# A change to a kernel

A Trainium2 kernel in raw Bass. Each change is traced through the code before it is run; then its result is given, and at the end why.

## The inputs

From the reference program:

~~~python
D_MODEL = 1024
BATCH = 1
SEQ = 1024
DEPTH = 2
N_A = DEPTH // 2
N_B = DEPTH - N_A
RET_HEADS = 4
RET_QK_DIM = D_MODEL // RET_HEADS
RET_V_DIM = 2 * D_MODEL // RET_HEADS
RET_CHUNK = 128
ROPE_BASE = 10000.0
RET_IN_WIDTH = 2 * RET_HEADS * RET_QK_DIM + 2 * RET_HEADS * RET_V_DIM
FOX_HEADS = 16
FOX_HEAD_DIM = D_MODEL // FOX_HEADS
Q_BLOCK = 128
FORGET_BIAS_CENTER = 2.0
D_FF = 4 * D_MODEL
EPS = 1e-6
MAX_POS_OFFSET = 4096
kernel_name = "yoco_retention_forgetting_attention_adaln"
_drawn_inputs = setup_inputs
def setup_inputs(seed: int = 0) -> dict:
    key = jax.random.key(seed)
    ks = jax.random.split(key, 24)
    f32 = jnp.float32
    D = D_MODEL
    def w(k, shape, fan_in, s=1.0):
        return jax.random.normal(k, shape, f32) * (s * fan_in ** -0.5)
    def gain(k, shape):
        return 1.0 + 0.02 * jax.random.normal(k, shape, f32)
    x = jax.random.normal(ks[0], (BATCH, SEQ, D), f32)
    c = jax.random.normal(ks[1], (BATCH, D), f32)
    offset = jax.random.randint(ks[2], (BATCH, 1), 0, MAX_POS_OFFSET, dtype=jnp.int32)
    positions = offset + jnp.arange(SEQ, dtype=jnp.int32)[None, :]
    return {
        "x": x,
        "c": c,
        "positions": positions,
        "norm_mix_gain": gain(ks[3], (DEPTH, D)),
        "norm_mlp_gain": gain(ks[4], (DEPTH, D)),
        "w_ada": w(ks[5], (DEPTH, D, 6 * D), D, 0.5),
        "b_ada": 0.02 * jax.random.normal(ks[6], (DEPTH, 6 * D), f32),
        "w_mlp_in": w(ks[7], (DEPTH, D, D_FF), D),
        "w_mlp_out": w(ks[8], (DEPTH, D_FF, D), D_FF),
        "ret_w_in": w(ks[9], (N_A, D, RET_IN_WIDTH), D),
        "ret_norm_gain": gain(ks[10], (N_A, RET_HEADS, RET_V_DIM)),
        "ret_w_out": w(ks[11], (N_A, RET_HEADS * RET_V_DIM, D), RET_HEADS * RET_V_DIM),
        "kv_norm_gain": gain(ks[12], (D,)),
        "kv_w_ada": w(ks[13], (D, 2 * D), D, 0.5),
        "kv_b_ada": 0.02 * jax.random.normal(ks[14], (2 * D,), f32),
        "kv_w": w(ks[15], (D, 2 * D + FOX_HEADS), D),
        "forget_bias": FORGET_BIAS_CENTER + 0.1 * jax.random.normal(ks[16], (FOX_HEADS,), f32),
        "k_norm_gain": gain(ks[17], (FOX_HEAD_DIM,)),
        "fox_w_in": w(ks[18], (N_B, D, 2 * D), D),
        "q_norm_gain": gain(ks[19], (N_B, FOX_HEAD_DIM)),
        "fox_w_out": w(ks[20], (N_B, D, D), D),
    }
def setup_inputs(seed=0):
    import zlib
    import numpy as np
    out = dict(_drawn_inputs(seed))
    spreads = {}
    factors = {'norm_mix_gain': 7.494,
     'norm_mlp_gain': 4.746,
     'ret_norm_gain': 8.0,
     'kv_norm_gain': 31.413,
     'kv_b_ada': 8.0,
     'forget_bias': 8.0,
     'k_norm_gain': 32.922,
     'q_norm_gain': 32.906}
    for name, (base, spread) in spreads.items():
        noise = np.random.default_rng([zlib.crc32(name.encode()), seed]).standard_normal(out[name].shape)
        drawn = base * np.exp(spread * noise) if base else spread * noise
        out[name] = __import__('jax').numpy.asarray(drawn.astype(out[name].dtype))
    for name, factor in factors.items():
        out[name] = (out[name] * factor).astype(out[name].dtype)
    return out
~~~

## The kernel

This version passes the check below. Parts that the changes do not touch are left out, as marked.

~~~python
from contextlib import ExitStack
import numpy as np
import concourse.bass as bass
from concourse import mybir
ALU = mybir.AluOpType
ACT = mybir.ActivationFunctionType
AX = mybir.AxisListType
F32 = mybir.dt.float32
F32R = mybir.dt.float32r
BF16 = mybir.dt.bfloat16
I32 = mybir.dt.int32
P = 128
D = 1024
S = 1024
KT = D // P
HALF = 512
# ... lines 17 to 24 left out
W_QK, W_V = 0, 8
W_RET = 16
W_MLP0 = 24
W_FK, W_FV = 28, 32
W_FQ, W_OG = 36, 40
W_FOX = 44
W_MLP1 = 48
A_QK, A_V, A_MLP0 = 8, 24, 56
A_FK, A_FF, A_FV, A_FQ, A_OG, A_MLP1, A_OUT = 60, 68, 69, 85, 93, 101, 105
# ... lines 34 to 36 left out
Z_RET, Z_MLP0, Z_FOX, Z_MLP1 = 0, 32, 36, 52
ZR_MLP1 = 36
# ... lines 39 to 44 stand in the diff
    def add(self, ins):
        ins.then_inc(self.sem, 1)
# ... lines 47 to 50 left out
    def loop(self, i, per, ahead=0):
# ... lines 52 to 57 left out
def build(nc, x, vec_a, vec_b, forget_bias, positions, w_ada, kv_w_ada, w_mlp_in, w_mlp_out, ret_w_in,
          ret_w_out, kv_w, fox_w_in, fox_w_out, ret_decay, out):
    with ExitStack() as ctx:
# ... lines 61 to 101 left out
        (misc,), (sq_high,), (q1_first, k1_first) = region(
            20 * 1024, [("misc", [P, 5, S], F32)], [("sq_high", [P, 2, S], F32R)], [("q1_first", [P, S], F32R), ("k1_first", [P, S], F32R)])
        (low_tiles,), (xb_hi, xb_lo) = region(
            8 * 1024, [("low_tiles", [P, 2, S], F32)], [("xb_hi", [P, S], F32R), ("xb_lo", [P, S], F32R)])
# ... lines 106 to 114 left out
        c_act = sb("c_act", [P, KT])
        lane_sum = sb("lane_sum", [P, P])
        ada_lanes = sb("ada_lanes", [P, 32])
# ... lines 118 to 127 left out
        rows_a, rows_b = low_tiles[0:112, 1, 0:P], low_tiles[0:67, 1, P:2 * P]
        wf_raw = low_tiles[:, 1, 2 * P:3 * P].rearrange("p (k n) -> p k n", n=FOX_HEADS)
        relu_out = low_tiles[:]
        t_stage = misc[:, 0:4, :].rearrange("p a (b n) -> p (a b) n", n=HALF)
        p_copy = low_tiles[:].rearrange("p a (b n) -> p (a b) n", n=HALF)
# ... lines 133 to 138 stand in the diff
        y_ret = misc[:, 0:2, :].rearrange("p a (b n) -> p (a b) n", n=HALF)
        y_sq = misc[:, 2, :].rearrange("p (b n) -> p b n", n=HALF)
        z_ret = misc[:, 3, :].rearrange("p (b n) -> p b n", n=HALF)
        rstd_ret = misc[:, 4, 0:HALF]
# ... lines 143 to 151 left out
        f_hi_row, f_lo_row, plus_row = (misc[0:FOX_HEADS, n, :] for n in (1, 0, 2))
        minus_row = low_tiles[0:FOX_HEADS, 1, :]
        MIX0_G, MLP_G, KV_G, RET_G, C_AT, KG, QG, FREQ = 0, 16, 32, 40, 56, 64, 65, 66
        ps = ctx.enter_context(nc.psum_tensor("ps", [P, 4, 2, HALF], F32))
# ... lines 156 to 161 stand in the diff
            return slice(hf * HALF, (hf + 1) * HALF)
        def h_item(b, pos):
# ... lines 164 to 194 left out
        ada_loaded = [sem(f"ada_loaded{i}") for i in range(2)]
# ... lines 196 to 204 left out
        ada_acc_done, ada_ps_done, ada_read = sem("ada_acc_done"), sem("ada_ps_done"), sem("ada_read")
        ada_turned = sem("ada_turned")
        angle_ready, c_trig_done = sem("angle_ready"), sem("c_trig_done")
        rot_done = sem("rot_done")
        hsq_ready, hsum_full = sem("hsq_ready"), sem("hsum_full")
        hsq_high_done, hsq_low_done = sem("hsq_high_done"), sem("hsq_low_done")
        hvar_ready, hrstd_done = sem("hvar_ready"), sem("hrstd_done")
# ... lines 212 to 223 left out
        f_log_hi, f_sum_lo, f_saved = sem("f_log_hi"), sem("f_sum_lo"), sem("f_saved")
        qk_hi_done, qk_lo_done = sem("qk_hi_done"), sem("qk_lo_done")
        qk_hi_saved = [sem(f"qk_hi_saved{i}") for i in range(2)]
# ... lines 227 to 231 left out
        s_full, s_read, max_split_done, max_loaded = (
# ... lines 233 to 255 left out
        HF0 = 4
# ... lines 257 to 298 left out
        V_ORDER, FV_ORDER = (0, 1, 2, 3, 4, 5, 6, 7), (2, 3, 4, 5, 6, 7, 0, 1)
# ... lines 300 to 304 left out
        FIRST_SRC = (1, 2, 4, 1, 2, 4)
# ... lines 306 to 323 left out
        for n, (b, i) in enumerate(P_OF):
# ... lines 325 to 327 left out
            for m in range(4):
                for at in ADDS[i]:
                    before = tile_adds.get((at, m), 0)
# ... lines 331 to 363 left out
        def split_part(t, first, count, n=HALF):
# ... lines 365 to 370 left out
        def in_batch(q, b, rows=sum_rows):
            raw = (lambda: raw_part(q, 0, 0, 8), lambda: rows(0, 2), lambda: rows(2, 2),
# ... lines 373 to 429 left out
        def _(sp):
# ... lines 431 to 433 left out
            def load_pair(p, slot, src, first=False):
                if not first:
                    sp.wait_ge(lo_done, p - 1)
                dst = w_raw[:, slot, :].rearrange("p (k m) -> p k m", k=src.shape[1])
                sp.dma_start(dst, src).then_inc(w_loaded[slot], 16)
            def in_pair(w, col):
                return in_w(w)[:, :, bass.ds(col, 256)]
            def out_pair(w, row, j):
                rows = w[bass.ds(row, 512), :].rearrange("(k p) n -> p k n", p=P)
# ... lines 443 to 455 stand in the diff
                        col = w * D + g * 256
                        sp.dma_start(slabs[g][:, w, 4 * x:4 * x + 4, :], in_w(w_ada[0])[:, 4 * x:4 * x + 4, col:col + 256])\
# ... lines 458 to 465 left out
            load_slab(2)
            sp.wait_ge(a_full, 7)
# ... lines 468 to 494 stand in the diff
                else:
                    sp.wait_ge(split_lo_done, in_split(0, q - 2, 3))
                dst = w_raw[:, q % 2, :].rearrange("p (k m) -> p k m", k=KT)
# ... lines 498 to 518 stand in the diff
                sp.dma_start(xT[quarter(n // 2, n % 2)], x_quarter(n // 2, n % 2)).then_inc(x_moved[n], 16)
            with sp.Fori(1, RET_HEADS) as h:
                for j in range(2):
                    load_pair(h * 2 + (W_RET + j), j, out_pair(ret_w_out, h * 512, j))
            def mlp_loads(base, layer, d_end):
# ... lines 524 to 528 left out
                def load_in(q):
# ... lines 530 to 534 left out
                    sp.dma_start(dst, in_pair(w_mlp_in[layer], 512 + 256 * q)).then_inc(in_loaded[q % 2], 16)
# ... lines 536 to 546 left out
                def load_a(b, n, parts=(0, 1)):
                    kh, mh, kp = SLABS[b], n // 2, n % 2
                    row, each = (0, 16)[b] * P, kh // 2
                    src = w_mlp_out[layer][row:row + 2 * kh * P, mh * HALF:mh * HALF + HALF]
                    src = src.rearrange("(k two p) n -> two p k n", two=2, p=P)[kp]
                    for x in parts:
                        dst = blk_a[n][:, x * each * HALF:(x + 1) * each * HALF].rearrange("p (k n) -> p k n", n=HALF)
                        sp.dma_start(dst, src[:, x * each:x * each + each, :]).then_inc(blk_a_loaded[n][x], 16)
# ... lines 555 to 583 left out
                load_pair(base + 2, 0, out_pair(w_mlp_out[layer], 28 * P, 0))
                load_pair(base + 3, 1, out_pair(w_mlp_out[layer], 28 * P, 1), first=True)
            mlp_loads(W_MLP0, 0, D_MLP0)
            sp.dma_start(wf_raw, in_w(kv_w)[:, :, 2 * D:2 * D + FOX_HEADS]).then_inc(small_loaded, 16)
# ... lines 588 to 599 stand in the diff
                    row = fox_tiles(h)[2][68 + n:69 + n, :].bitcast(F32)
                    sp.dma_start(row, max_rows[8 * n:8 * n + 8, :]).then_inc(max_loaded, 16)
            for g in range(2):
                for j in range(2):
                    load_pair(g * 2 + (W_FOX + j), j, out_pair(fox_w_out, g * 512, j))
                for h in range(9) if g == 0 else range(9, FOX_HEADS):
                    if h == 0:
                        sp.wait_ge(h_part_free, 1)
                        for dst, src in head_parts(1)[:4]:
                            sp.dma_start(dst, src).then_inc(second_qk_loaded, 16)
# ... lines 610 to 619 left out
        def _(pool):
# ... lines 621 to 626 left out
            for m in (ident, ident_b):
                if m is ident_b:
                    for t in range(3, 8):
                        pool.dma_start(xin[t], x[t * P:(t + 1) * P, :]).then_inc(stage_dma[t], 16)
                    pool.dma_start(misc[:, 4, :].bitcast(I32), positions.partition_broadcast(P)).then_inc(pos_loaded, 16)
# ... lines 632 to 649 left out
            def sum_squares(a):
                for hf in range(2):
                    squares_before, sums_before = 16 * a - 8 + 8 * hf, 13 * (a - 1) + 7 * hf
                    for k in range(1, 8 - hf):
# ... lines 654 to 656 left out
                        before = squared[:, 0, half(hf)] if k == 1 else rstd[:, half(hf)]
# ... lines 658 to 716 left out
            def mlp(layer):
                def load_b(e):
                    n = prod_of[e]
                    b, i = P_OF[n]
                    src, before, _ = src_of[e]
# ... lines 722 to 820 left out
            def prep(p, slot, first=False):
                act.wait_ge(w_loaded[slot], (p // 2) * 16 + 16 if isinstance(p, int) else p * 8 + (16 - 8 * slot))
                if not first:
                    act.wait_ge(w_begun, p)
                nc.scalar.activation(w_hi[:, slot, :], w_raw[:, slot, :], ACT.Copy).then_inc(hi_done, 1)
# ... lines 826 to 1291 left out
        def _(dve):
            step = Tally(dve_step)
            TT, TS, STT = nc.vector.tensor_tensor, nc.vector.tensor_scalar, nc.vector.scalar_tensor_tensor
            def chain(ins):
                step.add(ins)
                dve.wait_ge(dve_step, step.now())
            def prep(p, slot):
# ... lines 1299 to 1323 stand in the diff
                ins.then_inc(ada_read, 1)
            def modulation(b, scale_at, gain_at):
                STT(out=mod[:, b, :], in0=ada[:, scale_at:scale_at + KT], scalar=1.0,
                    in1=vec[:, gain_at:gain_at + KT], op0=ALU.add, op1=ALU.mult).then_inc(mod_done, 1)
                dve.wait_ge(mod_done, b + 4)
            def scaled(b, pos):
# ... lines 1330 to 1332 left out
                STT(out=h_temp(b, pos), in0=xT[:, k, half(hf)], scalar=mod[:, b, k:k + 1], in1=rstd[:, half(hf)],
                    op0=ALU.mult, op1=ALU.mult).then_inc(xn_ready, 1)
# ... lines 1335 to 1339 left out
            def normed(b, first, last):
                for pos in range(first, last):
                    scaled(b, pos)
                    if pos > first:
                        h_low(b, pos - 1)
                h_low(b, last - 1)
# ... lines 1346 to 1375 left out
            def part(g, x):
# ... lines 1377 to 1380 left out
                for k in range(4 * x, 4 * x + 4):
                    raw = slabs[g][:, :, k, :]
# ... lines 1383 to 1387 left out
                    ins = STT(out=ada_part, in0=raw, scalar=c_act[:, k:k + 1], in1=ada_part, op0=ALU.mult, op1=ALU.add)
# ... lines 1389 to 1392 left out
            def first_columns(g):
# ... lines 1394 to 1396 left out
                ins = TT(both(ada), mod_ps(g)[:, 0:4].rearrange("p (w k) -> p w k", k=2), both(bias_a), ALU.add)
# ... lines 1398 to 1441 left out
            chain(TS(turns, angle, 1 / TWO_PI, MAGIC, ALU.mult, ALU.add))
            chain(TS(posf, turns, MAGIC, None, ALU.subtract))
            for c in (c1, c2, c3):
                chain(STT(out=angle, in0=posf, scalar=-c, in1=angle, op0=ALU.mult, op1=ALU.add))
# ... lines 1446 to 1457 stand in the diff
                chain(TT(t2, x2, sinT[:], ALU.mult))
                step.add(TT(x1, x1, cosT[:], ALU.mult))
                chain(TT(x2, x2, cosT[:], ALU.mult))
                step.add(TT(x1, x1, t2, ALU.subtract))
                TT(x2, x2, t1, ALU.add).then_inc(rot_done, 1)
# ... lines 1463 to 1498 stand in the diff
                minus = (quarter(0, 0), quarter(0, 0), quarter(1, 0), quarter(1, 1))[i]
                at = quarter(*plus)
# ... lines 1501 to 1510 left out
            def gate_t_low(i):
                raw, hi, lo = gate_t_tiles(i)
                dve.wait_ge(split_hi_done, t_split(0, i))
                TT(lo, raw, hi.bitcast(F32), ALU.subtract).then_inc(split_lo_done, 1)
# ... lines 1515 to 1526 left out
            def gate_low(q, b):
                raw, hi, lo = in_batch(q, b, gate_sum_rows)
                dve.wait_ge(split_hi_done, in_split(0, q, b))
                TT(lo, raw, hi.bitcast(F32), ALU.subtract).then_inc(split_lo_done, 1)
            def gate_add(q, n):
# ... lines 1532 to 1535 left out
                    dve.wait_ge(stage_dma[T_SLOT + 1 - n], T_G + 16 * q)
# ... lines 1537 to 1558 stand in the diff
            gate_t_low(2)
# ... lines 1560 to 1590 stand in the diff
                STT(out=x_half, in0=bank[ring[q % 4]], scalar=ada[:, gate + q % 8:gate + q % 8 + 1],
                    in1=x_half, op0=ALU.mult, op1=ALU.add).then_inc(d_free, 1)
            def next_input(a, b, first, d_end, gate, ring, next_pair, scale_at, gain_at):
# ... lines 1594 to 1622 left out
                h_low(b, 6)
# ... lines 1624 to 1630 stand in the diff
                if first:
# ... lines 1632 to 1635 left out
                def scores(c):
                    dve.wait_ge(score_full, h * 4 + (c + 1))
                    TT(rs[:, c % 2, :], bank[4 + c % 2][:, 0:384], decay[:, 0:384], ALU.mult).then_inc(score_done, 1)
# ... lines 1639 to 1647 left out
                def state(c, d):
                    dve.wait_ge(kv_full, h * 6 + (2 * c + d + 1))
                    STT(out=ret_state[:, d, :], in0=ret_state[:, d, :], scalar=chunk_decay[:], in1=bank[6 + d],
                        op0=ALU.mult, op1=ALU.add).then_inc(state_done, 1)
                def z(hf, v):
# ... lines 1653 to 1658 left out
                    STT(out=z_ret[:, v % 2, :], in0=y_ret[:, v, :], scalar=gain_now[:, v:v + 1],
                        in1=rg[:, v, cols], op0=ALU.mult, op1=ALU.mult).then_inc(y_used, 1)
                    dve.wait_ge(y_used, h * 8 + (4 * hf + v + 1))
                    dve.wait_ge(yrstd_done, h * 2 + (hf + 1))
                    TT(z_ret[:, v % 2, :], z_ret[:, v % 2, :], rstd_ret, ALU.mult).then_inc(z_ready, 1)
# ... lines 1664 to 1669 left out
                def add_squares(hf, v):
# ... lines 1671 to 1673 left out
                    before = y_sq[:, 0, :] if v == 1 else y_acc
# ... lines 1675 to 1725 left out
            def mlp(layer, w_base, a_base, z_base, ready_base, gate):
                def square(s, j, out):
                    dve.wait_ge(a_free, s * 4 + (a_base + j + 1))
                    src = relu_out[:, j % 2, :]
                    if len(out.shape) == 3:
                        src = src.rearrange("p (b n) -> p b n", n=HALF)
# ... lines 1732 to 1743 left out
                def token_sums(i):
# ... lines 1745 to 1751 left out
                    for k in range(4) if i else ():
                        if i == 2:
                            t3 = xT[:, k, half(1)]
                            dve.wait_ge(in_sum_done, t_summed(layer + 1, 1))
                            ins = STT(out=t3, in0=xT[:, 4 + k, half(1)], scalar=shift_diff[:, k:k + 1], in1=t3,
# ... lines 1757 to 1924 left out
            def head_norms(trips, w_base, a_base, u_base, gain_at, tiles_free, between=None, begun=False):
# ... lines 1926 to 1929 left out
                def low(u, j):
                    dve.wait_ge(qk_hi_done, u + (j + 1))
                    TT(stage[:, j, :], stage[:, j, :], qk_hi[:, j % 2, :].bitcast(F32), ALU.subtract)\
                        .then_inc(qk_lo_done, 1)
# ... lines 1934 to 1960 left out
            def forget_weights_low():
                nc.vector.memset(wf[:].bitcast(F32), 0.0).then_inc(wf_zero_lo, 1)
                dve.wait_ge(wf_hi_done, 1)
# ... lines 1964 to 1975 stand in the diff
            STT(out=f_soft, in0=f_val, scalar=-1.0, in1=f_val, op0=ALU.mult, op1=ALU.max).then_inc(f_sum_lo, 1)
            nc.vector.memset(f_one, 1.0)
            dve.wait_ge(f_log_hi, 2)
            chain(STT(out=f_soft, in0=f_val, scalar=0.0, in1=f_soft, op0=ALU.min, op1=ALU.subtract))
            nc.vector.tensor_tensor_scan(f_val, f_one, f_soft, 0.0, ALU.mult, ALU.add).then_inc(f_sum_lo, 1)
# ... lines 1981 to 1988 left out
            def row_max(h, t):
# ... lines 1990 to 1992 left out
                if h == 0:
                    nc.vector.tensor_reduce(neg_max[:, i:i + 1], tile[:, 0:w], AX.X, ALU.max, negate=True)\
                        .then_inc(s_read, 1)
                else:
                    nc.vector.tensor_tensor_reduce(out=tile[:, 0:w], in0=tile[:, 0:w], in1=row_mask[:, S - w:S],
                                                   scale=-1.0, scalar=3e38, op0=ALU.add, op1=ALU.min,
                                                   accum_out=neg_max[:, i:i + 1]).then_inc(s_read, 1)
            def split_max(h):
                dve.wait_ge(s_read, h * 9 + 8)
# ... lines 2002 to 2004 left out
            def copy_max(h):
                dve.wait_ge(s_full, h * 9 + 9)
                nc.vector.tensor_copy(max_rows, score_pair(h, 8)[0:16, 0:P]).then_inc(s_read, 1)
            def y_gate(h, n):
# ... lines 2009 to 2014 left out
                TT(y_fox[mine, cols], bank[6 + n][mine, :], log_sum[sums, n, :], ALU.mult).then_inc(y_read, 1)
# ... lines 2016 to 2018 left out
                TT(y_fox[mine, cols], y_fox[mine, cols], fog[mine, cols], ALU.mult).then_inc(y_gated, 1)
            def z_low(pr, n):
                cols = slice(HALF * n, HALF * (n + 1))
                dve.wait_ge(z_hi_done, Z_FOX + pr * 2 + n + 1)
                TT(z_lo[:, pr % 4, cols], y_fox[:, cols], z_hi[:, pr % 4, cols].bitcast(F32), ALU.subtract)\
# ... lines 2024 to 2030 stand in the diff
            for t in (4, 5):
# ... lines 2032 to 2042 left out
            def next_max(h, tiles):
                if h + 1 < FOX_HEADS:
# ... lines 2045 to 2050 stand in the diff
                    next_max(h, (6, 7))
                else:
# ... lines 2053 to 2083 left out
        def _(pe):
            MM = nc.tensor.matmul
            mean_of_all = mean_all[:, 0:1].broadcast_to([P, P])
            def split_product(outs, hi, lo, b_hi, b_lo, k, last_k, begin, end, first_k=0):
                first, last = k == first_k, k == last_k
# ... lines 2089 to 2148 left out
            def ada_sums(chunk, ada_ps=ada_ps):
                pe.wait_ge(ada_turned, chunk)
                pe.wait_ge(ada_read, chunk)
                MM(ada_ps[:, 0:32], lane_sum[:], ada_lanes[:], start=True, stop=True,
                   skip_group_check=True).then_inc(ada_ps_done, 1)
# ... lines 2154 to 2230 left out
            def v_unit(i, w_base, a_base, order, between=None, upper_free=None):
                for slot in range(2):
                    pe.wait_ge(lo_done, i * 2 + (w_base + slot + 1))
                    for n, t in enumerate(order):
                        if slot == 0 and n in (0, 2):
                            pe.wait_ge(a_free, i * 8 + (a_base - (n == 0)))
                        if slot == 0 and t == 4 and upper_free:
                            pe.wait_ge(*upper_free)
                        tokens = slice(t * P, (t + 1) * P)
                        for k in range(4):
                            kt, cols = slot * 4 + k, slice(k * HALF, (k + 1) * HALF)
                            m = MM(bank[t], h_hi[:, kt, tokens], w_hi[:, slot, cols], start=kt == 0, stop=False)
                            if n == 0 and k == 0:
                                m.then_inc(w_begun, 1)
                            MM(bank[t], h_hi[:, kt, tokens], w_lo[:, slot, cols], start=False, stop=False)
                            m = MM(bank[t], h_lo[:, kt, tokens], w_hi[:, slot, cols], start=False, stop=kt == KT - 1)
                        if slot == 1:
                            m.then_inc(a_full, 1)
                        if slot == 1 and t == 5 and between:
                            pe.wait_ge(a_free, i * 8 + (a_base + 1))
                            between()
# ... lines 2252 to 2275 left out
            def in_body(i, w_base, a_base, after=None, b=None, between=None, half_way=None):
                if b is not None:
                    in_two_units(i * 2 + w_base, 0, i * 4 + a_base, a_base % 2, b, between or half_way)
                    for j in (2, 3):
                        in_unit(i * 2 + (w_base + 1), 1, j % 2, i * 4 + (a_base + j), (a_base + j) % 2)
                        if after and j == 2:
                            after(0)
                            after(1)
                    return
                for j in range(4):
                    in_unit(i * 2 + (w_base + j // 2), j // 2, j % 2, i * 4 + (a_base + j), (a_base + j) % 2)
                    if after and j:
                        after(j - 1)
                if after:
                    after(3)
# ... lines 2291 to 2318 left out
            for j in (2, 3):
                in_unit(W_QK + 1, 1, j % 2, A_QK + j, (A_QK + j) % 2)
            in_two_units(W_QK + 2, 0, A_QK + 4, A_QK % 2, 0)
# ... lines 2322 to 2338 stand in the diff
                def turn(c):
                    if c == 0 and first:
# ... lines 2341 to 2380 left out
                                   start=b == 0, stop=b == 1)
                        m.then_inc(kv_full, 1)
# ... lines 2383 to 2389 stand in the diff
                    for vt in range(VT):
                        for b, cols in ((0, slice(P, P + C)), (1, slice(0, P))):
# ... lines 2392 to 2408 left out
                    pe.wait_ge(ysq_added, h * 6 + (3 * hf + 3))
                    MM(bank[7 if hf else 4], mean_of_all, y_acc, start=True, stop=True).then_inc(yvar_full, 1)
# ... lines 2411 to 2417 stand in the diff
                turn(1)
                across(1)
# ... lines 2420 to 2443 left out
            def mlp(layer, w_base, a_base, d_base, z_base, b, between, after):
                def product(n):
                    i, at = P_OF[n][1], (n + 1) % 2 * 4
                    for e in pieces_of[n]:
# ... lines 2448 to 2450 left out
                        for k in range(2):
                            first = e == pieces_of[n][0] and k == 0
                            last = e == pieces_of[n][-1] and k == 1
# ... lines 2454 to 2488 left out
            def head_sums(u, j):
                pe.wait_ge(hsq_low_done, u + (j + 1))
                if j >= 2:
                    pe.wait_ge(hvar_ready, u + (j - 1))
# ... lines 2493 to 2495 left out
                m.then_inc(hsum_full, 1)
# ... lines 2497 to 2506 left out
            for k in range(KT):
                for hf in range(2):
                    for h in (h_hi, h_lo):
                        m = MM(bank[2 * (A_FF % 2) + hf], wf[:, k, :], h[:, k, half(hf)], start=k == 0 and h is h_hi,
# ... lines 2511 to 2518 stand in the diff
                job, i = h * 9 + t, 7 - t
                a1, b1, a2, b2 = fox_tiles(h)
                if t == 0 and h == 0:
                    pe.wait_ge(hvar_ready, 16)
# ... lines 2523 to 2530 left out
                if job >= 2:
                    pe.wait_ge(s_read, job - 1)
# ... lines 2533 to 2541 left out
            def max_transpose(h):
                pe.wait_ge(max_split_done, h * 2 + 2)
                pe.wait_ge(s_read, h * 9 + 7)
# ... lines 2545 to 2560 left out
            def values(h, n):
# ... lines 2562 to 2574 left out
                MM(bank[6 + hf][:, HALF - w:HALF], keys, probs[:, probs_slot(e), 0:w],
                   start=b == 0, stop=n in (HF0 - 1, NF - 1)).then_inc(pv_done, 1)
# ... lines 2577 to 2598 left out
            for i in range(2):
                for j in range(4 if i == 0 else 2):
# ... lines 2601 to 2606 stand in the diff
            for h in range(FOX_HEADS):
                logits(h, 0)
                logits(h, 1)
# ... lines 2610 to 2615 stand in the diff
                        if n == transpose_at(h):
                            max_transpose(h + 1)
                    values(h, n)
                if h % 8 == 7:
                    g = h // 8
                    pe.wait_ge(s_read, min(h + 2, FOX_HEADS) * 9)
# ... lines 2622 to 2643 left out
def kernel(x, c, positions, norm_mix_gain, norm_mlp_gain, w_ada, b_ada, w_mlp_in, w_mlp_out, ret_w_in,
# ... lines 2645 to 2651 left out
    ahead = np.arange(S)[None, :] - np.arange(P)[:, None]
# ... lines 2653 to 2676 left out
~~~

## The check

Each version is built for the chip and then run in the instruction-level simulator with its race detector on. The run must end, and the outputs must be finite and agree with the reference within bounds. A version can fail by a data race, a semaphore race, a deadlock, NaN or inf, wrong values, a read of memory that it has not written, or a refusal by the build. The simulator fills memory that was never written with NaN and refuses most reads of bytes that still belong to an earlier tile. The race detector takes semaphore waits and drains, with what follows from them, as order. Queue order serves between TensorE's matmuls and transposes, except in the row-tile case below; on another engine it does not order a compute instruction's write after an earlier compute instruction's read, whatever the distance. It also counts as data races, when nothing orders them, two engines on one PSUM bank and 32-partition quadrant, reads included; two matmuls from different row tiles of one tiling mode into one bank and quadrant; and two Pool instructions in which different Q7 cores both read or both write the same 16 partitions, the cores being counted from each operand's start partition. A wait on an engine's compute instruction covers its earlier compute instructions. Most reads of SBUF or PSUM bytes last written under another tensor's name are refused, padding included.

## Change 1, to the kernel above

~~~diff
--- before.py
+++ after.py
@@ -39,6 +39,7 @@
 E_QK, E_V, E_FK, E_FV, E_FQ, E_OG = 16, 80, 80, 112, 112, 144
 T_V, T_G, T_FK, T_FV, T_FQ = 16, 144, 272, 272, 336
 ADA0, ADA1, ADAKV = 0, 48, 96
+CHUNK_AT = {2: 2, 3: 3, 4: 4, 5: 5, 6: 6, 7: 7, 8: 12, 9: 13, 10: 8, 11: 9, 12: 10, 13: 11}
 class Tally:
     def __init__(self, sem):
         self.sem, self.n, self.run = sem, 0, 0
@@ -133,6 +134,7 @@
         c22_kept = misc[:, 4, 0:HALF]
         ada_raw = misc[:, 0:2, :]
         ada_acc = misc[:, 2, :]
+        ada_raw_up, ada_acc_up = misc[:, 3:5, :], low_tiles[:, 1, :]
         ada_part = low_tiles[:, 1, HALF:S].rearrange("p (a n) -> p a n", n=2 * P)
         slab_m, slab_s = (t[:, 0:4, :].rearrange("p (w a) (b n) -> p w (a b) n", w=2, n=2 * P) for t in (misc, stage))
         slabs = (slab_h[:], slab_m, slab_s, slab_t[:])
@@ -156,6 +158,7 @@
         pair = [ps[:, b, :, :].rearrange("p a n -> p (a n)") for b in range(4)]
         bank = [ps[:, b // 2, b % 2, :] for b in range(8)]
         ada_ps, ada_ps_v, ada_ps_g = bank[6], bank[0], bank[3]
+        ada_ps_fv, ada_ps_og, ada_ps_fox = bank[2], bank[4], bank[7]
         def stat_ps(a, hf):
             return bank[hf + (4 if a == 3 else 0)]
         def half(hf):
@@ -443,13 +446,18 @@
                 return rows[:, :, j * 512:(j + 1) * 512]
             def half_pair(w, j, col):
                 return w[j * 512:(j + 1) * 512, bass.ds(col, 512)].rearrange("(k p) n -> p k n", p=P)
-            def ada_load(chunk, k, w, col):
-                if isinstance(chunk, int) and chunk == 2 and k < 2:
+            def ada_load(at, k, raw=ada_raw):
+                chunk = CHUNK_AT[at]
+                if (at, k) < (2, 2):
                     sp.wait_ge(columns_full, 4)
                 else:
-                    sp.wait_ge(ada_acc_done, chunk * 8 + (k - 17))
-                sp.dma_start(ada_raw[:, k % 2, :], w[k * P:(k + 1) * P, bass.ds(col, 1024)])\
-                  .then_inc(ada_loaded[k % 2], 16)
+                    sp.wait_ge(ada_acc_done, at * 8 + (k - 17))
+                w = kv_w_ada if chunk >= 12 else w_ada[chunk // 6]
+                col = chunk % 6 * 1024
+                sp.dma_start(raw[:, k % 2, :], w[k * P:(k + 1) * P, col:col + 1024]).then_inc(ada_loaded[k % 2], 16)
+            def ada_loads(at, first, last, raw=ada_raw):
+                for k in range(first, last):
+                    ada_load(at, k, raw)
             def load_slab(g):
                 for x in range(2):
                     for w in range(2):
@@ -468,27 +476,32 @@
             sp.wait_ge(sq_ready, 7)
             load_pair(1, 1, in_pair(ret_w_in, 256), first=True)
             load_slab(3)
-            def body(p, srcs, chunk, w_a, col_a, ahead=False):
-                if ahead:
-                    for j in range(2):
-                        load_pair(p + (2 + j), j, srcs[j])
-                for j in range(2):
-                    if not ahead:
-                        load_pair(p + (2 + j), j, srcs[j])
-                    for k in range(4 * j, 4 * j + 4):
-                        ada_load(chunk, k, w_a, col_a)
-            body(W_QK, [in_pair(ret_w_in, 512 + 256 * j) for j in range(2)], 2, w_ada[0], 2048, True)
-            with sp.Fori(1, 3) as i:
-                body(i * 2 + W_QK, [in_pair(ret_w_in, i * 512 + 512 + 256 * j) for j in range(2)],
-                     i + 2, w_ada[0], i * 1024 + 2048)
+            def key_pair(p):
+                load_pair(p, p % 2, in_pair(ret_w_in, 256 * p))
+            def value_pair(p):
+                load_pair(p, p % 2, half_pair(ret_w_in, p % 2, 2048 + (p - W_V) // 2 * 512))
             def x_quarter(hf, kh):
                 return x_s[4 * kh:4 * kh + 4, :, half(hf)].rearrange("k p n -> p k n")
-            body(W_V - 2, [half_pair(ret_w_in, j, 2048) for j in range(2)], 5, w_ada[0], 5120)
+            key_pair(2)
+            key_pair(3)
+            ada_loads(2, 0, 4)
+            key_pair(4)
+            ada_loads(2, 4, 8)
+            key_pair(5)
+            key_pair(6)
+            ada_loads(3, 0, 4)
+            key_pair(7)
+            ada_loads(3, 4, 8)
+            value_pair(W_V)
+            ada_loads(4, 0, 4)
+            value_pair(W_V + 1)
+            ada_loads(4, 4, 8)
             for n in range(4):
                 sp.dma_start(x_quarter(n // 2, n % 2), xT[quarter(n // 2, n % 2)]).then_inc(x_moved[n], 16)
-            with sp.Fori(0, 3) as i:
-                body(i * 2 + W_V, [half_pair(ret_w_in, j, i * 512 + 2560) for j in range(2)],
-                     i + 6, w_ada[1], i * 1024)
+            for i in range(3):
+                for j in range(2):
+                    value_pair(W_V + 2 * i + 2 + j)
+                    ada_loads(5 + i, 4 * j, 4 * j + 4)
             def load_gate(q):
                 if q < 2:
                     sp.wait_ge(lo_done, W_V + 7 + q)
@@ -498,21 +511,14 @@
                 sp.dma_start(dst, in_pair(ret_w_in, 4096 + 256 * q)).then_inc(in_loaded[q % 2], 16)
             for j in range(2):
                 load_gate(j)
-                for k in range(4 * j, 4 * j + 4):
-                    ada_load(9, k, w_ada[1], 3072)
             for q in range(NG):
-                w_a, col_a = ((w_ada[1], 4096), (w_ada[1], 5120), (kv_w_ada, 0), (kv_w_ada, 1024))[q // 2]
-                k0 = 4 * (q % 2)
-                for k in range(k0, k0 + 2):
-                    ada_load(10 + q // 2, k, w_a, col_a)
+                ada_loads(8 + q // 4, q % 4 * 2, q % 4 * 2 + 2)
                 if q + 2 < NG:
                     load_gate(q + 2)
                 else:
                     j = q + 2 - NG
                     sp.wait_ge(split_lo_done, in_split(0, q, 3))
                     load_pair(W_RET + j, j, out_pair(ret_w_out, 0, j), first=True)
-                for k in range(k0 + 2, k0 + 4):
-                    ada_load(10 + q // 2, k, w_a, col_a)
             sp.wait_ge(c_added, added(0, NG - 1, 3))
             sp.wait_ge(ret_second_loaded, 48)
             for n in range(4):
@@ -588,12 +594,29 @@
             with sp.Fori(0, 2) as i:
                 for j in range(2):
                     load_pair(i * 2 + (W_FK + j), j, in_pair(kv_w, i * 512 + 256 * j))
-            with sp.Fori(0, 2) as i:
-                for j in range(2):
-                    load_pair(i * 2 + (W_FV + j), j, half_pair(kv_w, j, i * 512 + 1024))
-            with sp.Fori(0, 4) as i:
-                for j in range(2):
-                    load_pair(i * 2 + (W_FQ + j), j, in_pair(fox_w_in, i * 512 + 256 * j))
+            def fv_pair(n):
+                load_pair(W_FV + n, n % 2, half_pair(kv_w, n % 2, n // 2 * 512 + 1024))
+            def fox_pair(n):
+                load_pair(W_FQ + n, n % 2, in_pair(fox_w_in, n * 256))
+            fv_pair(0)
+            fv_pair(1)
+            for j in range(2):
+                sp.wait_ge(qk_hi_saved[j], 64)
+            sp.wait_ge(qk_lo_done, 8)
+            ada_loads(10, 0, 4, ada_raw_up)
+            fv_pair(2)
+            ada_loads(10, 4, 8, ada_raw_up)
+            fv_pair(3)
+            ada_loads(11, 0, 4, ada_raw_up)
+            fox_pair(0)
+            ada_loads(11, 4, 8, ada_raw_up)
+            for n in range(1, 8):
+                fox_pair(n)
+            for j in range(2):
+                sp.wait_ge(qk_hi_saved[j], 128)
+            sp.wait_ge(qk_lo_done, 16)
+            ada_loads(12, 0, 8, ada_raw_up)
+            ada_loads(13, 0, 8, ada_raw_up)
             def save_max(h):
                 sp.wait_ge(s_read, h * 9 + 9)
                 for n in range(2):
@@ -1299,25 +1322,28 @@
                 dve.wait_ge(hi_done, p + 1)
                 TT(w_lo[:, slot, :], w_raw[:, slot, :], w_hi[:, slot, :].bitcast(F32), ALU.subtract)\
                     .then_inc(lo_done, 1)
-            def ada_tile(chunk, k):
-                dve.wait_ge(ada_loaded[k % 2], (chunk - 2) * 64 + (16 * (k // 2) + 16))
-                raw = ada_raw[:, k % 2, :]
+            def ada_tile(at, k, ring=ada_raw, acc=ada_acc):
+                dve.wait_ge(ada_loaded[k % 2], (at - 2) * 64 + (16 * (k // 2) + 16))
+                raw = ring[:, k % 2, :]
                 if k == 0:
-                    ins = TS(ada_acc, raw, c_act[:, 0:1], None, ALU.mult)
+                    dve.wait_ge(ada_turned, at - 1)
+                    ins = TS(acc, raw, c_act[:, 0:1], None, ALU.mult)
                 else:
-                    dve.wait_ge(ada_acc_done, chunk * 8 + (k - 16))
-                    ins = STT(out=ada_acc, in0=raw, scalar=c_act[:, k:k + 1], in1=ada_acc,
-                              op0=ALU.mult, op1=ALU.add)
+                    dve.wait_ge(ada_acc_done, at * 8 + (k - 16))
+                    ins = STT(out=acc, in0=raw, scalar=c_act[:, k:k + 1], in1=acc, op0=ALU.mult, op1=ALU.add)
                 ins.then_inc(ada_acc_done, 1)
                 if k == KT - 1:
-                    ada_turn(chunk)
-            def ada_turn(chunk):
-                dve.wait_ge(ada_acc_done, chunk * 8 - 8)
-                nc.vector.tensor_reduce(ada_lanes[:], ada_acc.rearrange("p (b n) -> p b n", n=32), AX.X, ALU.add,
+                    ada_turn(at, acc)
+            def ada_turn(at, acc):
+                dve.wait_ge(ada_acc_done, at * 8 - 8)
+                nc.vector.tensor_reduce(ada_lanes[:], acc.rearrange("p (b n) -> p b n", n=32), AX.X, ALU.add,
                                         apply_transpose=True).then_inc(ada_turned, 1)
-            def ada_lane_columns(chunk, src=ada_ps):
-                dve.wait_ge(ada_ps_done, chunk - 1)
-                cols = bass.ds(chunk * 8, 8)
+            def ada_tiles(at, first, last, ring=ada_raw, acc=ada_acc):
+                for k in range(first, last):
+                    ada_tile(at, k, ring, acc)
+            def ada_lane_columns(at, src=ada_ps):
+                dve.wait_ge(ada_ps_done, at - 1)
+                cols = slice(CHUNK_AT[at] * 8, CHUNK_AT[at] * 8 + 8)
                 for a in range(4):
                     rows = slice(32 * a, 32 * a + 32)
                     ins = TT(ada[rows, cols], src[rows, a:32:4], bias_a[rows, cols], ALU.add)
@@ -1446,12 +1472,11 @@
             TS(sinT[:], angle, PI, -PI, ALU.min, ALU.max).then_inc(angle_ready, 1)
             dve.wait_ge(angle_ready, 1)
             STT(out=cosT[:], in0=sinT[:], scalar=-1.0, in1=sinT[:], op0=ALU.mult, op1=ALU.max).then_inc(angle_ready, 1)
-            def ada_tiles(chunk, j):
-                for k in ((0, 1, 2), (3, 4, 5), (6, 7), ())[j]:
-                    ada_tile(chunk, k)
             dve.wait_ge(c_trig_done, 3)
             def rotary(unit, j):
                 dve.wait_ge(a_free, unit + (A_QK + j + 2))
+                if unit + j:
+                    dve.wait_ge(rot_done, (unit + j) // 2)
                 x1, x2 = stage[:, j, :], stage[:, j + 1, :]
                 t1, t2 = stage[:, T_SLOT, :], stage[:, T_SLOT + 1, :]
                 step.add(TT(t1, x1, sinT[:], ALU.mult))
@@ -1463,36 +1488,27 @@
             def first_trip():
                 prep(W_QK + 2, 0)
                 rotary(0, 0)
-                for k in range(3):
-                    ada_tile(2, k)
+                ada_tiles(2, 0, 3)
                 rotary(0, 2)
             def second_trip():
                 prep(W_QK + 3, 1)
-                for k in range(3, KT):
-                    ada_tile(2, k)
+                ada_tiles(2, 3, 8)
                 rotary(4, 0)
                 prep(W_QK + 4, 0)
-                for k in range(4):
-                    ada_tile(3, k)
+                rotary(4, 2)
                 ada_lane_columns(2)
-                for k in range(4, KT):
-                    ada_tile(3, k)
-                rotary(4, 2)
-            def qk_trip(i, before=None):
-                for j in range(4):
-                    if j % 2 == 0:
-                        prep(i * 2 + (W_QK + j // 2 + 1), (j // 2 + 1) % 2)
-                    if before and j == 1:
-                        before()
-                    ada_tiles(i + 2, j)
-                    if j == 3:
-                        ada_lane_columns(i + 2)
-                    if j % 2:
-                        rotary(i * 4, j - 1)
+            def later_trip(i):
+                prep(i * 2 + (W_QK + 1), 1)
+                ada_tiles(i + 1, 0, 6)
+                rotary(i * 4, 0)
+                prep(i * 2 + (W_QK + 2), 0)
+                ada_tiles(i + 1, 6, 8)
+                rotary(i * 4, 2)
+                ada_lane_columns(i + 1)
             first_trip()
             second_trip()
-            qk_trip(2, before=lambda: ada_lane_columns(3))
-            qk_trip(3)
+            later_trip(2)
+            later_trip(3)
             def gate_t_sums(i):
                 out = xT[(quarter(0, 0), quarter(1, 1), quarter(1, 0), quarter(0, 1))[i]]
                 plus = ((1, 0), (1, 1), (1, 1), (0, 1))[i]
@@ -1537,22 +1553,21 @@
                 TT(g_tiles[:, row, :], gate_banks(q)[at], g_kept[kept], ALU.add).then_inc(c_added, 1)
             def v_trip(i):
                 prep(i * 2 + (W_V + 1), 1)
-                for k in range(KT):
-                    ada_tile(i + 6, k)
                 if i < 3:
+                    ada_tiles(5 + i, 0, 8)
                     prep(i * 2 + (W_V + 2), 0)
             v_trip(0)
             for n in range(4):
                 dve.wait_ge(x_moved[n], 16)
             gate_t_sums(0)
-            ada_lane_columns(6, ada_ps_v)
+            ada_lane_columns(5, ada_ps_v)
             v_trip(1)
             gate_t_sums(2)
-            ada_lane_columns(7, ada_ps_v)
+            ada_lane_columns(6, ada_ps_v)
             v_trip(2)
             gate_t_sums(1)
             gate_t_sums(3)
-            ada_lane_columns(8, ada_ps_v)
+            ada_lane_columns(7, ada_ps_v)
             gate_t_low(0)
             v_trip(3)
             gate_sums(0)
@@ -1560,31 +1575,26 @@
             gate_t_low(1)
             gate_low(0, 0)
             gate_low(0, 1)
-            ada_lane_columns(9, ada_ps_v)
             gate_low(0, 2)
             gate_t_low(3)
             gate_low(0, 3)
             for q in range(NG):
-                chunk = 10 + q // 2
                 if q:
                     gate_low(q, 3)
                 if q + 1 < NG:
                     gate_sums(q + 1)
                     gate_low(q + 1, 0)
-                if q and q % 2 == 0:
-                    ada_lane_columns(chunk - 1, ada_ps_g)
-                for k in range(4 * (q % 2), 4 * (q % 2) + 2):
-                    ada_tile(chunk, k)
+                if q == 4:
+                    ada_lane_columns(8, ada_ps_g)
+                ada_tiles(8 + q // 4, q % 4 * 2, q % 4 * 2 + 2)
                 if q + 1 < NG:
                     gate_low(q + 1, 1)
                 for n in range(3):
                     gate_add(q, n)
                 if q + 1 < NG:
                     gate_low(q + 1, 2)
-                for k in range(4 * (q % 2) + 2, 4 * (q % 2) + 4):
-                    ada_tile(chunk, k)
             prep(W_RET, 0)
-            ada_lane_columns(13, ada_ps_g)
+            ada_lane_columns(9, ada_ps_g)
             def add_job(d_job, q, gate, ring):
                 dve.wait_ge(d_full, d_job + (q + 1))
                 x_half = xT[:, q % 8, half(q // 8)]
@@ -1624,7 +1634,7 @@
                 h_low(b, 7)
                 dve.wait_ge(rstd_done, 2 * a + 1 + FIRST_ROOTS)
                 normed(b, 8, 16)
-            dve.wait_ge(ada_read, 14)
+            dve.wait_ge(ada_read, 10)
             def ret_head(h, add, first=False):
                 chain(nc.vector.tensor_copy(gain_now[:], vec[:, bass.ds(h * VT + RET_G, VT)]))
                 decay, q_scale = (rdec_first, qdec_first) if first else (rdec, qdec)
@@ -1964,12 +1974,21 @@
                 dve.wait_ge(small_loaded, 64)
                 TT(wf[:, :, 32:32 + H16], wf_raw, wf[:, :, 0:H16].bitcast(F32), ALU.subtract).then_inc(wf_zero_lo, 1)
             head_norms(2, W_FK, A_FK, 0, KG, (stat_full, 5 + FIRST_ROOTS), forget_weights_low)
-            for n in range(1, 5):
-                prep(W_FV + n, n % 2)
+            fv_places = ada_raw_up, ada_acc_up
+            prep(W_FV + 1, 1)
+            ada_tiles(10, 0, 8, *fv_places)
+            prep(W_FV + 2, 0)
+            ada_tiles(11, 0, 4, *fv_places)
+            ada_lane_columns(10, ada_ps_fv)
+            ada_tiles(11, 4, 8, *fv_places)
+            prep(W_FV + 3, 1)
+            prep(W_FV + 4, 0)
             for j in range(4):
                 dve.wait_ge(stage_dma[j], E_FV)
             modulation(3, ADA1 + 8, MIX0_G + 8)
-            normed(3, 0, 16)
+            normed(3, 0, 8)
+            ada_lane_columns(11, ada_ps_fv)
+            normed(3, 8, 16)
             f_val, f_soft, f_one = (misc[0:H16, n, :] for n in (0, 1, 2))
             dve.wait_ge(a_free, A_FF + 1)
             chain(TT(f_val, f_val, misc[32:32 + H16, 0, :], ALU.add))
@@ -2024,7 +2043,11 @@
                     .then_inc(z_lo_done, 1)
             prep(W_OG + 1, 1)
             nc.vector.memset(fv_first[:, :, 64:128], 1.0).then_inc(ones_set, 1)
+            ada_tiles(12, 0, 8, ada_raw_up)
             prep(W_OG + 2, 0)
+            ada_tiles(13, 0, 4, ada_raw_up)
+            ada_lane_columns(12, ada_ps_og)
+            ada_tiles(13, 4, 8, ada_raw_up)
             for t in range(4):
                 row_max(0, t)
             prep(W_OG + 3, 1)
@@ -2045,6 +2068,8 @@
                     for t in tiles:
                         row_max(h + 1, t)
             for h in range(FOX_HEADS):
+                if h == 0:
+                    ada_lane_columns(13, ada_ps_fox)
                 if h % 8 == 0:
                     next_max(h, (0, 1, 2, 3, 4, 5))
                     y_gate(h, 0)
@@ -2322,17 +2347,16 @@
             in_unit(W_QK + 3, 1, 0, A_QK + 6, A_QK % 2)
             ada_sums(2)
             in_unit(W_QK + 3, 1, 1, A_QK + 7, (A_QK + 1) % 2)
-            in_body(2, W_QK, A_QK, b=0, half_way=lambda hf, k: ada_sums(3) if (hf, k) == (0, KT - 1) else None)
+            in_body(2, W_QK, A_QK, b=0)
+            ada_sums(3)
+            in_body(3, W_QK, A_QK, b=0)
             ada_sums(4)
-            in_body(3, W_QK, A_QK, b=0)
-            ada_sums(5)
-            with pe.Fori(0, 4) as i:
-                pe.wait_ge(ada_read, i + 6)
-                v_unit(i, W_V, A_V, V_ORDER, lambda: ada_sums(i + 6, ada_ps=ada_ps_v))
-            pe.wait_ge(ada_read, 10)
+            for i in range(4):
+                pe.wait_ge(ada_read, i + 5)
+                v_unit(i, W_V, A_V, V_ORDER, (lambda: ada_sums(i + 5, ada_ps=ada_ps_v)) if i < 3 else None)
             for q in range(NG):
                 in_products(0, q, ((A_V + 25, A_V + 26, A_V + 27), (A_MLP0, 0, 0)), gate_t_tiles, gate_banks,
-                            (lambda: ada_sums(9 + q // 2, ada_ps=ada_ps_g)) if q and q % 2 == 0 else None)
+                            (lambda: ada_sums(8, ada_ps=ada_ps_g)) if q == 4 else None)
             def ret_head(h, after=None, first=False):
                 def of(c):
                     return (rq_first, rk_first, rv_first) if first and c < 2 else (rq, rk, rv)
@@ -2383,7 +2407,7 @@
                 def inside(c):
                     pe.wait_ge(score_done, h * 4 + (c + 1))
                     if c == 0 and first:
-                        pe.wait_ge(ada_read, 14)
+                        pe.wait_ge(ada_read, 10)
                     if c == 2:
                         pe.wait_ge(y_copied, h * 8 + 4)
                     v, at = of(c)[2], C * (c % 2)
@@ -2411,7 +2435,7 @@
                 turn(0)
                 score(0)
                 if first:
-                    ada_sums(13, ada_ps=ada_ps_g)
+                    ada_sums(9, ada_ps=ada_ps_g)
                 state(0)
                 score(1)
                 inside(0)
@@ -2511,8 +2535,11 @@
                                stop=k == KT - 1 and h is h_lo)
             m.then_inc(a_full, 1)
             sums_of_last_two(4)
-            with pe.Fori(0, 2) as i:
-                v_unit(i, W_FV, A_FV, FV_ORDER, upper_free=(hvar_ready, 8))
+            for i in range(2):
+                if i:
+                    pe.wait_ge(ada_read, 11)
+                v_unit(i, W_FV, A_FV, FV_ORDER, lambda: ada_sums(10 + i, ada_ps=ada_ps_fv), upper_free=(hvar_ready, 8))
+            pe.wait_ge(ada_read, 12)
             in_body(0, W_FQ, A_FQ, lambda j: head_sums(8, j), 3)
             in_body(1, W_FQ, A_FQ, lambda j: head_sums(12, j), 3, after_trip(8))
             def score_tile(h, t):
@@ -2601,6 +2628,11 @@
                     in_unit(i * 2 + (W_OG + j // 2), j // 2, j % 2, i * 4 + (A_OG + j), (A_OG + j) % 2)
                     if (i, j) == (0, 0):
                         sums_of_last_two(12)
+                    if (i, j) == (0, 2):
+                        pe.wait_ge(hvar_ready, 16)
+                        ada_sums(12, ada_ps=ada_ps_og)
+                    if (i, j) == (0, 3):
+                        pe.wait_ge(ada_read, 13)
                     for t in {(0, 3): (0, 1), (1, 0): (2, 3), (1, 1): (4, 5)}.get((i, j), ()):
                         score_tile(0, t)
             last_og_units()
@@ -2610,6 +2642,11 @@
                 for n in range(NF):
                     if n + 2 < NF:
                         logits(h, n + 2)
+                    if (h, n) == (0, 0):
+                        pe.wait_ge(s_read, 9)
+                        ada_sums(13, ada_ps=ada_ps_fox)
+                    if (h, n) == (0, HF0):
+                        pe.wait_ge(ada_read, 14)
                     if h + 1 < FOX_HEADS:
                         for t in tiles_at(h, n):
                             score_tile(h + 1, t)
~~~

### Trace

1. Hunks in order.
 - `CHUNK_AT`: order position `at` to modulation chunk; 8, 9 become 12, 13 and 10 to 13 become 8 to 11.
 - New views `ada_raw_up` = misc[3:5], `ada_acc_up` = low_tiles[1]; PSUM names `ada_ps_fv` bank 2, `ada_ps_og` bank 4, `ada_ps_fox` bank 7.
 - SP: `ada_load`/`ada_loads` by `at`; the qk, V, FV and fox weight loops unrolled; loads 10 and 11 in FV, 12 and 13 after the fox weight pairs.
 - DVE: `ada_tile` gains ring, acc and a wait on `ada_turned`; `rotary` gains a wait on `rot_done`; trips, V, gate, FV, OG and head 0 re-placed; `ada_read` 14 becomes 10.
 - PE: `ada_sums` re-placed to match, with new `ada_read`, `s_read` and `hvar_ready` waits.

2. Addresses. at=2..5 give `w_ada[0]` columns 2048..5120; at=6,7 give `w_ada[1]` 0 and 1024; at=8,9 give `kv_w_ada` 0 and 1024; at=10..13 give `w_ada[1]` 2048..5120. `key_pair(p)` uses 256p, formerly `i*512+512+256j` for p=2i+2+j: equal. `value_pair(10)` uses 2560, as before. `fv_pair` and `fox_pair` also match. Each chunk is loaded once and lands at `CHUNK_AT[at]*8`.

3. Load counts. Tile (at,k) brings `ada_acc_done` to at*8+k-15. The load of k waits at*8+k-17, which is tile k-2, the slot's last reader. (2,2) waits 1; (8,0) waits 47 of 48; (13,7) waits 94, tile (13,5). `ada_loaded` gains 64 per slot per chunk, so `(at - 2) * 64 + ...` fits. Only one load per semaphore is in flight.

4. Turn counts. The old code needed `ada_turned` 13 after twelve turns, so it starts at 1 and `ada_turned >= at-1` is met by the previous turn. Is `ada_lanes` overwritten while PE reads it? The DVE order is turn 2, columns 2, turn 3, columns 3, and so on; columns(at) waits `ada_ps_done` at-1. In FV, `ada_lane_columns(10)` precedes tiles (11,4..7); in OG, columns 12 precede tiles (13,4..7). Every turn follows the previous sum.

5. Q/K phase, for a deadlock. SP issues pairs 2, 3, loads (2,0..3), pair 4 (`lo_done` 3, from prep 2), loads (2,4..7), pairs 5 and 6 (`lo_done` 4 and 5, from preps 3 and 4). DVE `second_trip` does prep 3, tiles 3..7, `rotary(4, 0)`, prep 4, `rotary(4, 2)`, columns 2. The sum `ada_sums(2)` stands before PE's last unit and needs turn 2, already done. `later_trip(2)`: prep 5 lets pair 7 go (`lo_done` 6), so (3,4) and (3,5) arrive. Columns 3 wait for the sum after `in_body(2)`, whose pairs 4 and 5 are prepared. `later_trip(3)`: prep 7 releases `value_pair(9)`, then (4,4..7). This closes.

6. `rotary` scratch. `rot_done >= (unit+j)//2`: (0,2) waits 1, (4,0) 2, (4,2) 3, (12,2) 7; each equals the rotations issued before. The wait orders rewriting t1 and t2 after their old reads, although a tile batch between the two rotations was removed.

7. V phase. v_unit 0 waits `ada_read` 5, met by columns 4. Sums 5, 6, 7 go to bank 0 after `a_free` shows the first tile, bank 0, copied. Units 1, 2, 3 wait 6, 7, 8. Unit 3 has no sum, so dropping the wait for 10 leaves no unread bank 0: columns 7 are covered by the wait for 8. Trip 3 has no tiles and SP loads none.

8. Gate phase. Eight q values take two tiles each: at=8 for q 0..3, at=9 for q 4..7. Turn 8 occurs at q=3; PE sums 8 at q=4, and columns 8 stand at q=4 where the old columns stood. Sum 9 follows `turn(0)`/`score(0)` in the first head; columns 9 give `ada_read` 10, which both the PE and DVE wait for. Last use of misc[0:3] is earlier than before.

9. Who needs which chunk? `modulation(3, ADA1 + 8, ...)` reads chunk 7, at=7. KV chunks 12 and 13 are at=8 and 9, before `ada_read` 10. Chunks 8..11 serve the fox gate and second MLP. DVE reading its own `ada` writes needs order: PE waits 11, 12, 13, 14, and DVE later waits on PE work, so that is transitive.

10. FV memory. misc[3:5] is apparently `qk_hi`: SP waits for `qk_hi_saved[j]` 64 (four units a slot, 16 each) and `qk_lo_done` 8. The region's definition is left out. Is low_tiles[1] free for `acc`? `wf_raw` lies there; its reader `forget_weights_low` is passed as `between` to `head_norms`, and tile (10,0) waits on a load issued after `qk_lo_done` 8. Where exactly `between` runs is left out. PE reads of squares precede the normalised rows behind `qk_lo_done`. FQ's later writes of `qk_hi` follow `normed(3)`, behind tile (11,7).

11. FV progress. `fv_pair(2)` waits `lo_done` 33 (prep FV+0), `fv_pair(3)` 34 (prep FV+1), `fox_pair(0)` 35 (prep FV+2, before tiles (11,4..7)). Sum 10 goes to bank 2 at n=3 of slot 1, after `a_free` A_FV+1; `FV_ORDER` starts with 2, so that is the copied bank. v_unit 1 waits `ada_read` 11. Sum 11 likewise; `ada_read` 12 comes after `normed(3, 0, 8)`, which needs only the finished FV unit, not FQ. `modulation` waits on its own `mod_done`, covering turn 11's read of low_tiles[1].

12. OG memory and progress. Loads 12 follow `fox_pair(7)` (`lo_done` 42, prep OG+1) plus 128 and 16 on the qk semaphores. Tiles 12 stand right after prep OG+1. acc is misc[2]; rows 0..15 held `f_one`/`plus_row`. The `f_saved` wait is left out, but FQ's `sq_high` overwrites misc[0:2], where the companion rows lie, so a save wait is needed there already. PE sums 12 into bank 4 after unit (0,2) and `hvar_ready` 16; OG units use banks 0 to 3. Score tiles start only after `ada_read` 13, met before tiles (13,4..7).

13. Head 0. PE waits `s_read` 9, the copy of the maxima that the logits already need, then writes bank 7. DVE's first act in the loop is columns 13, needing `ada_turned` 13, long done. `values` moves to bank 7 at n = HF0 = 4 (`bank[6 + hf]`), and `(h, n) == (0, HF0)` waits `ada_read` 14 first. Bank 7 is read by DVE alone meanwhile. The DVE holds back nothing PE needs for the first three logits.

14. Legality. DVE reads one PSUM input per add; PE reads SBUF only; a 32-column fp32 sum fits a bank. The Trainium skill's page on PSUM says two engines on one bank and quadrant collide, and the waits in steps 7, 11, 12 and 13 keep them apart. No buffer is allocated.

15. Weighing. Every count and order on the printed lines closes. The riskiest access is the use of low_tiles[1] and misc[2:5] in the FV and OG phases; it is closed by `sp.wait_ge(qk_lo_done, ...)` and `qk_hi_saved`, with some users' locations left out. Forecast: it passes.

Verdict before the run: it passes the check (chance of passing: 77 in 100).

### Result

The version passed the check. It also gave the right result on a Trainium2 chip.

## Why change 1 passed

A near version failed with a data race:

~~~text
RaceCondition: Single-core race (core 0)
WRITE(misc) without proper synchronization with prior op READ(misc) which is DVE instruction #1185, but this WRITE is only synchronized with DVE instructions through #1184. The current op is SDMA packets on HWDGE queue of SP (qSPDynamicHW) engines 0,1,2,3,4,5,6,7,8,9,10,11,12,13,14,15 (#177 on engine 0).
Prior Instruction I-7734 : DVE TensorTensor wait:S[qk_hi_done]>=8 out=[dt.float32@stage_set+3072:[[6144, 128], [1, 1024]]] in=[dt.float32@stage_set+3072:[[6144, 128], [1, 1024]], dt.float32@misc_set+4096:[[5120, 128], [1, 1024]]] op=AluOpType.subtract  update:S[qk_lo_done]++1
[cut]
~~~

From that version to this one (the hunks that bear on the fault; 3 others are left out):

~~~diff
--- before.py
+++ after.py
@@ -135,5 +135,5 @@
         ada_raw = misc[:, 0:2, :]
         ada_acc = misc[:, 2, :]
-        ada_raw_fv, ada_acc_fv = misc[:, 3:5, :], low_tiles[:, 1, :]
+        ada_raw_up, ada_acc_up = misc[:, 3:5, :], low_tiles[:, 1, :]
         ada_part = low_tiles[:, 1, HALF:S].rearrange("p (a n) -> p a n", n=2 * P)
         slab_m, slab_s = (t[:, 0:4, :].rearrange("p (w a) (b n) -> p w (a b) n", w=2, n=2 * P) for t in (misc, stage))
@@ -603,17 +603,19 @@
             for j in range(2):
                 sp.wait_ge(qk_hi_saved[j], 64)
-            ada_loads(10, 0, 4, ada_raw_fv)
+            sp.wait_ge(qk_lo_done, 8)
+            ada_loads(10, 0, 4, ada_raw_up)
             fv_pair(2)
-            ada_loads(10, 4, 8, ada_raw_fv)
+            ada_loads(10, 4, 8, ada_raw_up)
             fv_pair(3)
-            ada_loads(11, 0, 4, ada_raw_fv)
+            ada_loads(11, 0, 4, ada_raw_up)
             fox_pair(0)
-            ada_loads(11, 4, 8, ada_raw_fv)
+            ada_loads(11, 4, 8, ada_raw_up)
             for n in range(1, 8):
                 fox_pair(n)
-            sp.wait_ge(hsum_full, 16)
-            sp.wait_ge(f_saved, 160)
-            ada_loads(12, 0, 8)
-            ada_loads(13, 0, 8)
+            for j in range(2):
+                sp.wait_ge(qk_hi_saved[j], 128)
+            sp.wait_ge(qk_lo_done, 16)
+            ada_loads(12, 0, 8, ada_raw_up)
+            ada_loads(13, 0, 8, ada_raw_up)
             def save_max(h):
                 sp.wait_ge(s_read, h * 9 + 9)
~~~

`low` subtracts `qk_hi[:, j % 2, :]` from `stage` on DVE and raises `qk_lo_done`. The FV loads then put chunk 8 (at=10) into `ada_raw_up`, which is `misc[:, 3:5, :]`. Of the users of `qk_hi`, the near version waited there only for `qk_hi_saved[j]` 64; the `lo_done` waits of the weight pairs and the `ada_acc_done` wait in `ada_load` do not reach that subtraction. That shows the high halves were saved by DMA, and says nothing about the last subtraction that reads the same bytes.

Its message names that read: a DVE TensorTensor with `wait:S[qk_hi_done]>=8`, stage at +3072 (slot 3 of 1024) and misc at +4096 (slot 4), updating `qk_lo_done`. This fits `low(4, 3)`, the eighth. The SP write was ordered only through DVE #1184, one short of #1185. The writing DMA is likely load (10, 1), whose k % 2 = 1 picks slot 4.

Here `sp.wait_ge(qk_lo_done, 8)` stands before `ada_loads(10, 0, 4, ada_raw_up)`, and 8 is the increment of that very read. For at=12 and at=13, which also use `ada_raw_up` now, `sp.wait_ge(qk_lo_done, 16)` does the same after FQ; dropping that one is not run. The rule, from the message and the stated check: a DMA write over bytes an engine reads needs a wait or an explicit drain that shows that read complete (its own completion, that of a later compute instruction of that engine, or that of one that had itself waited for it), and a wait on another reader that is none of these does not serve.

The trace in hindsight. The forecast was right. Step 10 decided it, with `qk_lo_done` 8 beside `qk_hi_saved` 64, and step 15 named that wait as the closing line; it did not say that the saves alone would leave the subtraction open. Step 13 is false in "columns 13, needing ada_turned 13": `ada_lane_columns(13)` waits `ada_ps_done` 12, so DVE stands until PE has issued and finished `ada_sums(13)`; PE is the one that waits for `ada_turned` 13. Steps 10 and 12 rested on left-out lines: where `between` runs, the place of `qk_hi`, and the wait for `f_saved`. Step 13 also guessed what the logits need. The pass settles these for the simulator, and the separate chip run gave the right result.

To carry over. When a DMA is moved to reuse a buffer, list every reader of the old contents, the subtraction of the high part as well as the DMA that saves it, and check that a wait or an explicit drain shows the issuing queue the last count of each, for a compute reader also a later compute instruction of its engine, or one that had itself waited for it.
